# A change to a kernel

A Trainium2 kernel in Tile. Each change is traced through the code before it is run; then its result is given, and at the end why.

## The inputs

From the reference program:

~~~python
D_MODEL = 1024
BATCH = 1
SEQ = 4096
DEPTH = 1
D_G = D_MODEL // 4
N_GROUPS = 5
D_MIX = N_GROUPS * D_G
N_SUB = 4
HEAD_DIM = D_G // N_SUB
CONV_A = 3
CONV_D = 31
CHUNK = 128
POOL_WINDOWS = (2, 4, 8, 16)
MEM_LEN = 256
LN_EPS = 1e-5
DEEPNORM_ALPHA = (2.0 * DEPTH) ** 0.25
DEEPNORM_BETA = (8.0 * DEPTH) ** -0.25
SPLIT_SIZES = (D_G, D_G, D_G, D_G, D_G, D_G, D_G, D_G, D_G, D_MIX)
D_IN = sum(SPLIT_SIZES)
SPLIT_OFFSETS = tuple(int(o) for o in np.cumsum(SPLIT_SIZES)[:-1])
kernel_name = "hybrid_parallel_conv_sgu_pool_conformer_memxattn"
_drawn_inputs = setup_inputs
def setup_inputs(seed: int = 0) -> dict:
    key = jax.random.key(seed)
    ks = jax.random.split(key, 20)
    L = DEPTH
    def nrm(k, shape, scale):
        return jax.random.normal(k, shape, jnp.float32) * scale
    return {
        "x": nrm(ks[0], (BATCH, SEQ, D_MODEL), 1.0),
        "mem": nrm(ks[1], (BATCH, MEM_LEN, D_MODEL), 1.0),
        "w_in": nrm(ks[2], (L, D_MODEL, D_IN), D_MODEL ** -0.5),
        "conv_a_w": nrm(ks[3], (L, CONV_A, D_G), CONV_A ** -0.5),
        "sg_ln_g": 1.0 + nrm(ks[4], (L, D_G), 0.05),
        "sg_ln_b": nrm(ks[5], (L, D_G), 0.05),
        "sg_w": nrm(ks[6], (L, N_SUB, CHUNK, CHUNK), CHUNK ** -0.5),
        "sg_b": 1.0 + nrm(ks[7], (L, N_SUB, CHUNK), 0.1),
        "pool_w": nrm(ks[8], (L, N_SUB, HEAD_DIM, HEAD_DIM), HEAD_DIM ** -0.5),
        "pool_scale": 1.0 + nrm(ks[9], (L, D_G), 0.1),
        "cc_dw_w": nrm(ks[10], (L, CONV_D, D_G), CONV_D ** -0.5),
        "cc_dw_b": nrm(ks[11], (L, D_G), 0.02),
        "cc_ln_g": 1.0 + nrm(ks[12], (L, D_G), 0.05),
        "cc_ln_b": nrm(ks[13], (L, D_G), 0.05),
        "cc_pw_w": nrm(ks[14], (L, D_G, D_G), D_G ** -0.5),
        "w_kv": nrm(ks[15], (L, D_MODEL, 2 * D_G), D_MODEL ** -0.5),
        "w_out": nrm(ks[16], (L, D_MIX, D_MODEL), D_MIX ** -0.5 * DEEPNORM_BETA),
        "ln_g": 1.0 + nrm(ks[17], (L, D_MODEL), 0.05),
        "ln_b": nrm(ks[18], (L, D_MODEL), 0.05),
    }
def setup_inputs(seed=0):
    import zlib
    import numpy as np
    out = dict(_drawn_inputs(seed))
    spreads = {}
    factors = {'mem': 4.291,
     'sg_ln_g': 51.263,
     'sg_ln_b': 44.727,
     'sg_b': 33.235,
     'pool_scale': 22.829,
     'cc_dw_b': 8.0,
     'cc_ln_g': 33.556,
     'cc_ln_b': 30.047,
     'w_kv': 4.183}
    for name, (base, spread) in spreads.items():
        noise = np.random.default_rng([zlib.crc32(name.encode()), seed]).standard_normal(out[name].shape)
        drawn = base * np.exp(spread * noise) if base else spread * noise
        out[name] = __import__('jax').numpy.asarray(drawn.astype(out[name].dtype))
    for name, factor in factors.items():
        out[name] = (out[name] * factor).astype(out[name].dtype)
    return out
~~~

## The kernel

This version passes the check below.

~~~python
import math
from contextlib import ExitStack
import numpy as np
import concourse.bass as bass
import concourse.tile as tile
from concourse import mybir
from concourse.masks import make_identity
from concourse._compat import with_exitstack
F32 = mybir.dt.float32
F32R = mybir.dt.float32r
I32 = mybir.dt.int32
AF = mybir.ActivationFunctionType
ALU = mybir.AluOpType
AX = mybir.AxisListType
P = 128
SEQ = 4096
DM = 1024
NK = DM // P
T = 512
NB = SEQ // T
NC4 = T // P
DG = 256
DMIX = 1280
NKO = DMIX // P
EPS = 1e-5
ALPHA = 2.0 ** 0.25
TAPS = 31
HALO = 30
CH = 16
GC0 = math.sqrt(2.0 / math.pi)
GC1 = 0.044715
M_XA, M_BA, M_CA, M_U, M_V, M_XC, M_DA, M_DG, M_Q = (0, 2, 4, 6, 8, 10, 12, 14, 16)
M_GA, M_GB, M_GC, M_GD, M_GE = (18, 20, 22, 24, 26)
@with_exitstack
def trunk(ctx, tc, a, out):
    nc = tc.nc
    cp = ctx.enter_context(tc.tile_pool(name="cp", bufs=1))
    wp = ctx.enter_context(tc.tile_pool(name="wp", bufs=20))
    xp = ctx.enter_context(tc.tile_pool(name="xp", bufs=11))
    rp = ctx.enter_context(tc.tile_pool(name="rp", bufs=3))
    tp = ctx.enter_context(tc.tile_pool(name="tp", bufs=4))
    sp = ctx.enter_context(tc.tile_pool(name="sp", bufs=4))
    pm = ctx.enter_context(tc.tile_pool(name="pm", bufs=4, space=bass.MemoryType.PSUM))
    pa = ctx.enter_context(tc.tile_pool(name="pa", bufs=4, space=bass.MemoryType.PSUM))
    dp = ctx.enter_context(tc.tile_pool(name="dp", bufs=1, space=bass.MemoryType.DRAM))
    uid = [0]
    def nm(s):
        uid[0] += 1
        return f"{s}_{uid[0]}"
    SLOTS = {"din": 4, "acc": 3, "ln": 4, "gd": 4, "th": 2, "c": 6, "k": 7, "q": 2}
    def tt(tag):
        n = T + 32 if tag in ("din", "c") else T
        return tp.tile([P, n], F32, tag=tag, name=nm(tag), bufs=SLOTS[tag])
    def const(shape, src=None, dt=F32):
        t = cp.tile(shape, dt, name=nm("c"), tag=nm("ct"))
        if src is not None:
            nc.sync.dma_start(out=t, in_=src)
        return t
    def bank(pool, tag):
        return pool.tile([P, T], F32, tag=tag, name=nm(tag))
    def split(src, pool, tag):
        shape = list(src.shape)
        hi = pool.tile(shape, F32R, tag=tag, name=nm("hi"))
        lo = pool.tile(shape, F32R, tag=tag, name=nm("lo"))
        split_to(hi, lo, src)
        return hi, lo
    def split_to(hi, lo, src):
        nc.scalar.copy(out=hi, in_=src)
        nc.vector.tensor_tensor(out=lo, in0=src, in1=hi.bitcast(F32), op=ALU.subtract)
    def rstd_of(dst, var, n, eps):
        x = sp.tile([P, n], F32, tag="nx", name=nm("nx"))
        nc.vector.tensor_scalar(out=x, in0=var, scalar1=float(eps), scalar2=None, op0=ALU.add)
        y = sp.tile([P, n], F32, tag="ny", name=nm("ny"))
        nc.vector.tensor_scalar(out=y.bitcast(I32), in0=x.bitcast(I32), scalar1=-0.5, scalar2=float(0x5F3759DF),
                                op0=ALU.mult, op1=ALU.add)
        for it in range(3):
            s = sp.tile([P, n], F32, tag="na", name=nm("na"))
            nc.vector.tensor_tensor(out=s, in0=y, in1=y, op=ALU.mult)
            b = sp.tile([P, n], F32, tag="nb", name=nm("nb"))
            nc.vector.scalar_tensor_tensor(out=b, in0=s, scalar=-0.5, in1=x, op0=ALU.mult, op1=ALU.mult)
            z = dst if it == 2 else sp.tile([P, n], F32, tag="ny", name=nm("ny"))
            nc.vector.scalar_tensor_tensor(out=z, in0=b, scalar=1.5, in1=y, op0=ALU.add, op1=ALU.mult)
            y = z
    def load_w(m):
        raw = rp.tile([P, NK, P], F32, tag="raw", name=nm("wraw"))
        nc.sync.dma_start(out=raw, in_=a["w_in"][m])
        return split(raw, wp, "w")
    def load_x(b):
        his, los = [], []
        for k in range(0, NK, 2):
            raw = rp.tile([P, 2, T], F32, tag="raw", name=nm("xraw"))
            nc.sync.dma_start(out=raw, in_=a["xT"][:, k:k + 2, b * T:(b + 1) * T])
            hi, lo = split(raw, xp, "x")
            his += [hi[:, 0], hi[:, 1]]
            los += [lo[:, 0], lo[:, 1]]
        return his, los
    def inproj(w, x):
        whi, wlo = w
        xhi, xlo = x
        ps = bank(pm, "mm")
        for k in range(NK):
            nc.tensor.matmul(out=ps, lhsT=whi[:, k], rhs=xlo[k], start=(k == 0), stop=False)
            nc.tensor.matmul(out=ps, lhsT=wlo[:, k], rhs=xhi[k], start=False, stop=False)
            nc.tensor.matmul(out=ps, lhsT=whi[:, k], rhs=xhi[k], start=False, stop=(k == NK - 1))
        return ps
    h = [dp.tile([NKO, P, T], F32, tag=f"h{b}", name=f"h{b}") for b in range(NB)]
    ident = const([P, P])
    make_identity(nc, ident)
    def load_first():
        raw = rp.tile([P, NK, P], F32, tag="raw", name=nm("wraw"))
        w = [wp.tile([P, NK, P], F32R, tag="w", name=nm("w")) for _ in range(2)]
        his, los = [], []
        def half(k4):
            sl = slice(k4, k4 + 4)
            nc.sync.dma_start(out=raw[:, sl], in_=a["w_in"][M_DG, :, sl])
            split_to(w[0][:, sl], w[1][:, sl], raw[:, sl])
        half(0)
        for k in range(NK):
            if k == 4:
                half(4)
            if k % 2 == 0:
                hi, lo = (xp.tile([P, 2, T], F32R, tag="x", name=nm("x")) for _ in range(2))
            xr = tt("k" if k < 6 else "q")
            nc.sync.dma_start(out=xr, in_=a["xT"][:, k, :T])
            his.append(hi[:, k % 2])
            los.append(lo[:, k % 2])
            split_to(his[k], los[k], xr)
        return tuple(w), (his, los)
    PH_DA = [M_DG, M_DA, M_DG + 1, M_DA + 1, M_GD, M_GD + 1, M_XA, M_CA, M_BA, M_GA]
    PH_EB = [M_Q, M_V, M_V + 1, M_Q + 1, M_GE, M_U, M_GE + 1, M_U + 1, M_GB, M_GB + 1]
    PH_AC = [M_XA + 1, M_CA + 1, M_BA + 1, M_GA + 1, M_GC, M_GC + 1]
    def start(phase, first=None):
        w0, x = first or (load_w(phase[0]), load_x(0))
        w = {phase[0]: w0}
        for m in phase[1:]:
            w[m] = load_w(m)
        return w, x
    at_start = start(PH_DA, load_first())
    dww = const([P, 2, TAPS], a["dw_w"])
    caw = const([P, 2, 3], a["conv_a"])
    dwb1 = const([P, 2], a["dw_b"])
    dwb = const([P, 2])
    nc.vector.tensor_scalar(out=dwb, in0=dwb1, scalar1=2.0, scalar2=None, op0=ALU.mult)
    dlg = const([P, 2], a["cc_g"])
    dlb = const([P, 2], a["cc_b"])
    wpw = tt("k")[:, :2 * DG].rearrange("p (k n) -> p k n", k=2)
    nc.sync.dma_start(out=wpw, in_=a["pw"])
    cmask = const([P, 2], a["pool_mask"])
    cinv = const([P, 2], a["pool_inv"])
    ccnt = const([P, 2, CH], a["pool_cnt"])
    def pool_weights():
        bd = tt("c")[:, :2 * P].rearrange("p (i c) -> p i c", i=2)
        nc.vector.memset(bd, 0.0)
        for g in range(4):
            i, j = divmod(g, 2)
            nc.sync.dma_start(out=bd[64 * j:64 * j + 64, i, 64 * j:64 * j + 64], in_=a["pool_w"][g])
        sc = tt("c")[:, :DG]
        nc.sync.dma_start(out=sc, in_=a["pool_scale"])
        res = []
        for i in range(2):
            wt = rp.tile([P, NK, P], F32, tag="raw", name=nm("wct"))
            nc.sync.dma_start(out=wt, in_=a["w_cT"][i])
            wf = rp.tile([P, NK, P], F32, tag="raw", name=nm("wcf"))
            for k4 in range(0, NK, 4):
                ps = bank(pa, "ax").rearrange("p (k c) -> p k c", k=4)
                for k in range(4):
                    nc.tensor.matmul(out=ps[:, k], lhsT=wt[:, k4 + k], rhs=bd[:, i], start=True, stop=True)
                nc.vector.tensor_tensor(
                    out=wf[:, k4:k4 + 4], in0=ps,
                    in1=sc[:, None, P * i:P * i + P].broadcast_to([P, 4, P]), op=ALU.mult)
            res.append(split(wf, wp, "w"))
        return res
    halo = {}
    def keep(key, src):
        t = sp.tile([P, src.shape[1]], F32, tag=f"h{key[0]}", name=nm("hl"))
        nc.gpsimd.tensor_copy(out=t, in_=src)
        halo[key] = t
    def begin(b, key, dst):
        if b == 0:
            nc.gpsimd.memset(dst, 0.0)
        else:
            nc.gpsimd.tensor_copy(out=dst, in_=halo[key])
    def d_in(b, i, w, x):
        pg = inproj(w[M_DG + i], x)
        th = tt("th")
        nc.scalar.activation(out=th[:, :T], in_=pg, func=AF.Tanh, scale=0.5)
        pd = inproj(w[M_DA + i], x)
        din = tt("din")
        begin(b, ("d", i), din[:, :HALO])
        nc.vector.scalar_tensor_tensor(out=din[:, HALO:HALO + T], in0=th[:, :T], scalar=1.0, in1=pd,
                                       op0=ALU.add, op1=ALU.mult)
        keep(("d", i), din[:, T:T + HALO])
        return din
    def d_conv(din, i):
        acc = tt("acc")[:, :T]
        nc.scalar.activation(out=acc, in_=din[:, 0:T], func=AF.Identity, bias=dwb[:, i:i + 1],
                             scale=dww[:, i, 0:1])
        for k in range(1, TAPS):
            nc.vector.scalar_tensor_tensor(out=acc, in0=din[:, k:k + T], scalar=dww[:, i, k:k + 1],
                                           in1=acc, op0=ALU.mult, op1=ALU.add)
        return acc
    def gate(ps, tag):
        g = tt(tag)[:, :T]
        nc.scalar.activation(out=g, in_=ps, func=AF.Silu)
        return g
    def pooling(b, i, w, x):
        px = inproj(w[M_XC + i], x)
        xw = tt("c")
        begin(b, ("c", i), xw[:, :CH])
        nc.scalar.copy(out=xw[:, CH:CH + T], in_=px)
        keep(("c", i), xw[:, T:T + CH])
        s = xw
        shifts = (1, 2) if i == 0 else (1, 2, 4, 8)
        need = sum(shifts)
        end = CH + T
        for n, d in enumerate(shifts):
            need -= d
            st = CH - need
            r = tt("c")
            if n == len(shifts) - 1:
                nc.vector.scalar_tensor_tensor(out=r[:, st:end], in0=s[:, st - d:end - d],
                                               scalar=cmask[:, i:i + 1], in1=s[:, st:end],
                                               op0=ALU.mult, op1=ALU.add)
            else:
                nc.vector.tensor_tensor(out=r[:, st:end], in0=s[:, st:end], in1=s[:, st - d:end - d],
                                        op=ALU.add)
            s = r
        y = tt("c")[:, :T]
        nc.vector.scalar_tensor_tensor(out=y, in0=s[:, CH:end], scalar=cinv[:, i:i + 1],
                                       in1=xw[:, CH:end], op0=ALU.mult, op1=ALU.subtract)
        if b == 0:
            q = tt("c")
            nc.vector.tensor_tensor(out=q[:, :CH], in0=s[:, CH:2 * CH], in1=ccnt[:, i], op=ALU.mult)
            nc.vector.tensor_tensor(out=y[:, :CH], in0=q[:, :CH], in1=xw[:, CH:2 * CH], op=ALU.subtract)
        g = gate(inproj(w[M_GC + i], x), "c")
        nc.vector.tensor_tensor(out=y, in0=y, in1=g, op=ALU.mult)
        nc.sync.dma_start(out=h[b][4 + i], in_=y)
    def stats(toks):
        mv = sp.tile([P, NC4, 2], F32, tag="mv", name=nm("mv"))
        for c in range(NC4):
            st = sp.tile([P, 6], F32, tag="st", name=nm("st"))
            nc.vector.bn_stats(out=st, in_=toks[c])
            nc.vector.bn_aggr(out=mv[:, c], in_=st)
        rs = sp.tile([P, NC4], F32, tag="rs", name=nm("rs"))
        rstd_of(rs, mv[:, :, 1], NC4, 4.0 * EPS)
        return mv, rs
    def token_norm(srcs):
        toks = []
        for c2 in range(2):
            ps = bank(pa, "ax").rearrange("p (c n) -> p c n", c=2)
            for c in range(2):
                for i in range(2):
                    nc.tensor.transpose(out=ps[:, c, P * i:P * i + P],
                                        in_=srcs[i][:, (2 * c2 + c) * P:(2 * c2 + c + 1) * P], identity=ident)
                toks.append(ps[:, c])
        mv, rs = stats(toks)
        nb = sp.tile([P, NC4], F32, tag="nmr", name=nm("nmr"))
        nc.vector.scalar_tensor_tensor(out=nb, in0=mv[:, :, 0], scalar=-1.0, in1=rs, op0=ALU.mult, op1=ALU.mult)
        norms = []
        for c in range(NC4):
            if c % 2 == 0:
                n = tt("ln")[:, :T].rearrange("p (c n) -> p c n", c=2)
            nc.scalar.activation(out=n[:, c % 2], in_=toks[c], func=AF.Identity, bias=nb[:, c:c + 1],
                                 scale=rs[:, c:c + 1])
            norms.append(n[:, c % 2])
        return norms
    def d_out(b, norms, gd):
        zs = []
        for i in range(2):
            ps = bank(pa, "ax")
            for c in range(NC4):
                nc.tensor.transpose(out=ps[:, P * c:P * c + P], in_=norms[c][:, P * i:P * i + P],
                                    identity=ident)
            z = tt("ln")[:, :T]
            nc.scalar.activation(out=z, in_=ps, func=AF.Silu, bias=dlb[:, i:i + 1], scale=dlg[:, i:i + 1])
            zs.append(z)
        for i in range(2):
            ps = bank(pa, "ax")
            for k in range(2):
                nc.tensor.matmul(out=ps, lhsT=wpw[:, k, P * i:P * i + P], rhs=zs[k], start=(k == 0), stop=(k == 1))
            y = tt("ln")[:, :T]
            nc.vector.tensor_tensor(out=y, in0=ps, in1=gd[i], op=ALU.mult)
            nc.sync.dma_start(out=h[b][6 + i], in_=y)
    sgg = const([P, 2])
    def setup_eb():
        k1, k2 = ([tt("k").rearrange("p (j m) -> p j m", j=2).bitcast(F32R) for _ in range(2)] for _ in range(2))
        vm = tt("k")[:, :T].rearrange("p (i m) -> p i m", i=2)
        wT = tt("k")[:, :T].rearrange("p (h t) -> p h t", h=4)
        sgc = tt("k")[:, :DG].rearrange("p (i t) -> p i t", i=2)
        pk = [bank(pa, "ax") for _ in range(2)]
        pv = [bank(pa, "ax") for _ in range(2)]
        for k in range(NK):
            wk = tt("c")[:, :T]
            nc.sync.dma_start(out=wk, in_=a["w_kv"][k])
            mt = tt("c")[:, :256]
            nc.sync.dma_start(out=mt, in_=a["memT"][k])
            for i in range(2):
                nc.tensor.matmul(out=pk[i][:, :256], lhsT=wk[:, P * i:P * i + P], rhs=mt,
                                 start=(k == 0), stop=(k == NK - 1))
                nc.tensor.matmul(out=pv[i][:, :256], lhsT=mt[:, P * i:P * i + P], rhs=wk[:, 256:512],
                                 start=(k == 0), stop=(k == NK - 1))
        for i in range(2):
            nc.vector.memset(k2[i][64:].bitcast(F32), 0.0)
            for j in range(2):
                src = pk[i][64 * j:64 * j + 64, :256]
                for d in (0, 64):
                    nc.scalar.mul(out=k1[i][d:d + 64, j], in_=src, mul=0.125)
                nc.vector.scalar_tensor_tensor(out=k2[i][:64, j], in0=src, scalar=0.125,
                                               in1=k1[i][:64, j].bitcast(F32), op0=ALU.mult, op1=ALU.subtract)
            nc.scalar.mul(out=vm[:, i], in_=pv[i][:, :256], mul=0.5)
        raw = tt("c")[:, :T].rearrange("p (h t) -> p h t", h=4)
        nc.sync.dma_start(out=raw, in_=a["sg_wT"])
        nc.gpsimd.affine_select(out=wT, in_=raw, pattern=[[0, 4], [1, P]], compare_op=ALU.is_ge, fill=0.0,
                                base=0, channel_multiplier=-1)
        g0 = sp.tile([P, 2], F32, tag="g0", name="g0")
        nc.sync.dma_start(out=g0, in_=a["sg_g"])
        nc.vector.tensor_scalar(out=sgg, in0=g0, scalar1=0.25, scalar2=None, op0=ALU.mult)
        bb = tt("c")[:, :DG]
        nc.sync.dma_start(out=bb, in_=a["sg_b_bc"])
        bs = tt("c")[:, :DG].rearrange("p (i t) -> p i t", i=2)
        nc.sync.dma_start(out=bs, in_=a["sg_bs"])
        ps = bank(pa, "ax")
        for i in range(2):
            for j in range(2):
                g = 2 * i + j
                nc.tensor.matmul(out=ps[64 * j:64 * j + 64, P * i:P * i + P], lhsT=bb[:, 64 * g:64 * g + 64],
                                 rhs=wT[:, g], start=True, stop=True)
        s = tt("c")[:, :DG].rearrange("p (i t) -> p i t", i=2)
        nc.vector.tensor_tensor(out=s, in0=ps[:, :DG].rearrange("p (i t) -> p i t", i=2), in1=bs, op=ALU.add)
        nc.vector.tensor_scalar(out=sgc, in0=s, scalar1=0.25, scalar2=None, op0=ALU.mult)
        return (k1, k2), vm, wT, sgc
    def gelu2(ps):
        sq = tt("th")[:, :T]
        nc.scalar.activation(out=sq, in_=ps, func=AF.Square)
        z = tt("th")[:, :T]
        nc.vector.scalar_tensor_tensor(out=z, in0=sq, scalar=1.0 / GC1, in1=ps, op0=ALU.add, op1=ALU.mult)
        t = tt("th")[:, :T]
        nc.scalar.activation(out=t, in_=z, func=AF.Tanh, scale=GC0 * GC1)
        r = tt("din")[:, :T]
        nc.vector.scalar_tensor_tensor(out=r, in0=t, scalar=1.0, in1=ps, op0=ALU.add, op1=ALU.mult)
        return r
    def silu2(ps):
        t = tt("th")[:, :T]
        nc.scalar.activation(out=t, in_=ps, func=AF.Tanh, scale=0.5)
        r = tt("gd")[:, :T]
        nc.vector.scalar_tensor_tensor(out=r, in0=t, scalar=1.0, in1=ps, op0=ALU.add, op1=ALU.mult)
        return r
    def queries(i, w, x):
        pq = inproj(w[M_Q + i], x)
        qs = []
        for j in range(2):
            q = tt("q").bitcast(F32R)
            src = pq[64 * j:64 * j + 64]
            nc.scalar.copy(out=q[:64], in_=src)
            nc.vector.tensor_tensor(out=q[64:], in0=src, in1=q[:64].bitcast(F32), op=ALU.subtract)
            qs.append(q)
        return qs
    def softmax(i, qs, kk):
        pn = [[None] * NC4 for _ in range(2)]
        for c2 in range(2):
            sc = [bank(pa, "ax").rearrange("p (c m) -> p c m", c=2) for _ in range(2)]
            for c in range(2):
                t0 = (2 * c2 + c) * P
                for j in range(2):
                    for r, k in enumerate(kk):
                        nc.tensor.matmul(out=sc[j][:, c], lhsT=qs[j][:, t0:t0 + P], rhs=k[i][:, j],
                                         start=(r == 0), stop=(r == 1))
            for j in range(2):
                mx = sp.tile([P, 2], F32, tag="mx", name=nm("mx"))
                nc.vector.tensor_reduce(out=mx, in_=sc[j], axis=AX.X, op=ALU.max, negate=True)
                e = tt("c")[:, :T].rearrange("p (c m) -> p c m", c=2)
                su = sp.tile([P, 2], F32, tag="su", name=nm("su"))
                for c in range(2):
                    nc.scalar.activation(out=e[:, c], in_=sc[j][:, c], func=AF.Exp, bias=mx[:, c:c + 1],
                                         accum_out=su[:, c:c + 1])
                ri = sp.tile([P, 2], F32, tag="ri", name=nm("ri"))
                nc.vector.reciprocal(out=ri, in_=su)
                for c in range(2):
                    nc.vector.tensor_scalar(out=e[:, c], in0=e[:, c], scalar1=ri[:, c:c + 1], scalar2=None,
                                            op0=ALU.mult)
                    pn[j][2 * c2 + c] = e[:, c]
        return pn
    def values(b, i, pn, vm, w, x):
        po = bank(pa, "ax")
        for j in range(2):
            for mc in range(2):
                pt = bank(pa, "ax")
                for c in range(NC4):
                    nc.tensor.transpose(out=pt[:, P * c:P * c + P], in_=pn[j][c][:, P * mc:P * mc + P],
                                        identity=ident)
                pT = tt("acc")[:, :T]
                nc.scalar.copy(out=pT, in_=pt)
                g = 2 * i + j
                nc.tensor.matmul(out=po[64 * j:64 * j + 64], lhsT=vm[:, mc, 64 * g:64 * g + 64], rhs=pT,
                                 start=(mc == 0), stop=(mc == 1))
        g = silu2(inproj(w[M_GE + i], x))
        y = tt("ln")[:, :T]
        nc.vector.tensor_tensor(out=y, in0=po, in1=g, op=ALU.mult)
        nc.sync.dma_start(out=h[b][8 + i], in_=y)
    def inproj_tok(w, x, c2):
        xhi, xlo = x
        ps = bank(pm, "mm")
        for c in range(2):
            t0 = (2 * c2 + c) * P
            for k in range(NK):
                whi, wlo = w[M_V + k // 4]
                whi, wlo = (v.rearrange("p (k n) m -> p k (n m)", n=2)[:, k % 4] for v in (whi, wlo))
                for l, r in ((xlo, whi), (xhi, wlo), (xhi, whi)):
                    nc.tensor.matmul(out=ps[:, DG * c:DG * c + DG], lhsT=l[k][:, t0:t0 + P], rhs=r,
                                     start=(k == 0 and l is xlo), stop=(k == NK - 1 and l is xhi and r is whi))
        return ps
    def normed(vs):
        mv, rs = stats(vs)
        for c in range(NC4):
            nc.vector.tensor_scalar(out=vs[c], in0=vs[c], scalar1=mv[:, c, 0:1], scalar2=rs[:, c:c + 1],
                                    op0=ALU.subtract, op1=ALU.mult)
        return vs
    def mixing(b, vn, ug, wT, sgc):
        for i in range(2):
            ps = bank(pa, "ax")
            for c in range(NC4):
                for j in range(2):
                    g = 2 * i + j
                    nc.tensor.matmul(out=ps[64 * j:64 * j + 64, P * c:P * c + P],
                                     lhsT=vn[c][:, 64 * g:64 * g + 64], rhs=wT[:, g], start=True, stop=True)
            y = tt("ln")[:, :T]
            nc.vector.scalar_tensor_tensor(
                out=y.rearrange("p (c t) -> p c t", c=NC4), in0=ps.rearrange("p (c t) -> p c t", c=NC4),
                scalar=sgg[:, i:i + 1], in1=sgc[:, i:i + 1].broadcast_to([P, NC4, P]), op0=ALU.mult, op1=ALU.add)
            nc.vector.tensor_tensor(out=y, in0=y, in1=ug[i], op=ALU.mult)
            nc.sync.dma_start(out=h[b][2 + i], in_=y)
    def phase_eb(w, x, consts, ahead):
        kk, vm, wT, sgc = consts
        for b in range(NB):
            vs, us = [], []
            def v_of(c2):
                v = gelu2(inproj_tok(w, x, c2))
                vs.extend([v[:, :DG], v[:, DG:]])
            q0 = queries(0, w, x)
            v_of(0)
            p0 = softmax(0, q0, kk)
            v_of(1)
            vn = normed(vs)
            q1 = queries(1, w, x)
            values(b, 0, p0, vm, w, x)
            p1 = softmax(1, q1, kk)
            us = [gelu2(inproj(w[M_U], x))]
            values(b, 1, p1, vm, w, x)
            us.append(gelu2(inproj(w[M_U + 1], x)))
            ug = []
            for i in range(2):
                g = silu2(inproj(w[M_GB + i], x))
                nc.gpsimd.tensor_tensor(out=g, in0=g, in1=us[i], op=ALU.mult)
                ug.append(g)
            if b < NB - 1:
                x = load_x(b + 1)
            else:
                got = ahead()
            mixing(b, vn, ug, wT, sgc)
        return got
    def short_conv(b, i, w, x):
        xs = tt("c")[:, :T]
        nc.scalar.copy(out=xs, in_=inproj(w[M_XA + i], x))
        pca = inproj(w[M_CA + i], x)
        pr = tt("c")
        begin(b, ("a", i), pr[:, :2])
        nc.vector.tensor_tensor(out=pr[:, 2:2 + T], in0=pca, in1=xs, op=ALU.mult)
        keep(("a", i), pr[:, T:T + 2])
        acc = tt("c")[:, :T]
        nc.scalar.activation(out=acc, in_=pr[:, 0:T], func=AF.Copy, scale=caw[:, i, 0:1])
        for k in (1, 2):
            nc.vector.scalar_tensor_tensor(out=acc, in0=pr[:, k:k + T], scalar=caw[:, i, k:k + 1],
                                           in1=acc, op0=ALU.mult, op1=ALU.add)
        pba = inproj(w[M_BA + i], x)
        y = tt("c")[:, :T]
        nc.vector.tensor_tensor(out=y, in0=pba, in1=acc, op=ALU.mult)
        g = gate(inproj(w[M_GA + i], x), "c")
        nc.vector.tensor_tensor(out=y, in0=y, in1=g, op=ALU.mult)
        nc.sync.dma_start(out=h[b][i], in_=y)
    def phase_da(w, x, ahead):
        tail = None
        for b in range(NB):
            dins = [d_in(b, i, w, x) for i in range(2)]
            if tail is not None:
                norms = token_norm(tail[0])
            gd = [gate(inproj(w[M_GD + i], x), "gd") for i in range(2)]
            short_conv(b, 0, w, x)
            if tail is not None:
                d_out(b - 1, norms, tail[1])
            if b < NB - 1:
                x = load_x(b + 1)
            else:
                got = ahead()
            tail = ([d_conv(dins[i], i) for i in range(2)], gd)
        d_out(NB - 1, token_norm(tail[0]), tail[1])
        return got
    def phase_ac(w, x, ahead):
        for b in range(NB):
            short_conv(b, 1, w, x)
            for i in range(2):
                pooling(b, i, w, x)
            if b < NB - 1:
                x = load_x(b + 1)
            else:
                got = ahead()
        return got
    def load_out():
        wo = []
        for k in range(NKO):
            raw = rp.tile([P, DM], F32, tag="raw", name=nm("woraw"))
            nc.sync.dma_start(out=raw, in_=a["w_out"][k])
            wo.append(split(raw, wp, "w"))
        return wo
    def load_h(b):
        hh = []
        for k in range(0, NKO, 2):
            raw = rp.tile([P, 2, T], F32, tag="raw", name=nm("hraw"))
            nc.sync.dma_start(out=raw, in_=h[b][k:k + 2].rearrange("k p t -> p k t"))
            if k < 4:
                hi, lo = split(raw, xp, "x")
                hh += [(hi[:, 0], lo[:, 0]), (hi[:, 1], lo[:, 1])]
            else:
                for j in range(2):
                    hi, lo = (tt(("din", "ln", "gd")[k // 2 - 2])[:, :T].bitcast(F32R) for _ in range(2))
                    split_to(hi, lo, raw[:, j])
                    hh.append((hi, lo))
        return hh
    def to_eb():
        return *start(PH_EB), setup_eb()
    def to_ac():
        w, x = start(PH_AC)
        w[M_XC], w[M_XC + 1] = pool_weights()
        return w, x
    w, x, consts = phase_da(*at_start, to_eb)
    w, x = phase_eb(w, x, consts, to_ac)
    wo = phase_ac(w, x, load_out)
    lng, lnb = ([tt("k")[:, :T] for _ in range(2)] for _ in range(2))
    for n in range(2):
        nc.sync.dma_start(out=lng[n], in_=a["ln_g"][:, T * n:T * n + T])
        nc.sync.dma_start(out=lnb[n], in_=a["ln_b"][:, T * n:T * n + T])
    hn = load_h(0)
    for b in range(NB):
        hh = hn
        for c in range(NC4):
            r0 = b * T + c * P
            if c == 2 and b < NB - 1:
                hn = load_h(b + 1)
            r = [tt("c")[:, :T] for _ in range(2)]
            for n in range(2):
                nc.sync.dma_start(out=r[n], in_=a["x"][r0:r0 + P, T * n:T * n + T])
            st = sp.tile([P, 2, 6], F32, tag="st2", name=nm("st2"))
            ps = [bank(pm, "mm") for _ in range(2)]
            steps = [(n, k) for k in range(NKO) for n in range(2)]
            if r0 == SEQ - P:
                steps.sort()
            for n, k in steps:
                hi, lo = hh[k]
                whi, wlo = wo[k]
                for l, ww in ((lo, whi), (hi, wlo), (hi, whi)):
                    nc.tensor.matmul(out=ps[n], lhsT=l[:, P * c:P * c + P], rhs=ww[:, T * n:T * n + T],
                                     start=(k == 0 and l is lo), stop=(k == NKO - 1 and ww is whi and l is hi))
            for n in range(2):
                nc.vector.scalar_tensor_tensor(out=r[n], in0=r[n], scalar=ALPHA, in1=ps[n],
                                               op0=ALU.mult, op1=ALU.add)
                nc.vector.bn_stats(out=st[:, n], in_=r[n])
            mv = sp.tile([P, 2], F32, tag="mv2", name=nm("mv2"))
            nc.vector.bn_aggr(out=mv, in_=st)
            rs = sp.tile([P, 1], F32, tag="rs2", name=nm("rs2"))
            rstd_of(rs, mv[:, 1:2], 1, EPS)
            for n in range(2):
                nc.vector.scalar_tensor_tensor(out=r[n], in0=r[n], scalar=mv[:, 0:1], in1=lng[n],
                                               op0=ALU.subtract, op1=ALU.mult)
                nc.vector.scalar_tensor_tensor(out=r[n], in0=r[n], scalar=rs, in1=lnb[n],
                                               op0=ALU.mult, op1=ALU.add)
                nc.sync.dma_start(out=out[r0:r0 + P, T * n:T * n + T], in_=r[n])
def _layout(i):
    c = np.ascontiguousarray
    f = {k: np.asarray(v) for k, v in i.items()}
    def ch(v, n=2):
        return c(v.reshape(n, P).T)
    w_in = f["w_in"][0]
    wt = c(w_in.reshape(NK, P, 28, P).transpose(2, 1, 0, 3))
    wt[M_V:M_V + 2] = w_in[:, M_V * P:M_V * P + DG].reshape(2, 4, P, 2, P).transpose(0, 2, 1, 3, 4).reshape(2, P, NK, P)
    cols = np.arange(P)
    win = np.zeros((2, P), np.int64)
    win[0] = np.where(cols < 64, 2, 4)
    win[1] = np.where(cols < 64, 8, 16)
    t1 = np.arange(1, CH + 1)
    arrays = {
        "x": c(f["x"][0]),
        "xT": c(f["x"][0].T.reshape(NK, P, SEQ).transpose(1, 0, 2)),
        "w_in": wt,
        "w_cT": c(w_in[:, M_XC * P:M_XC * P + DG].T.reshape(2, P, NK, P)),
        "w_out": c(f["w_out"][0].reshape(NKO, P, DM)),
        "w_kv": c(f["w_kv"][0].reshape(NK, P, 512)),
        "memT": c(f["mem"][0].T.reshape(NK, P, 256)),
        "dw_w": c(f["cc_dw_w"][0].T.reshape(2, P, TAPS).transpose(1, 0, 2)),
        "dw_b": ch(f["cc_dw_b"][0]),
        "cc_g": ch(f["cc_ln_g"][0]),
        "cc_b": ch(f["cc_ln_b"][0]),
        "pw": c(f["cc_pw_w"][0].reshape(2, P, DG).transpose(1, 0, 2)),
        "pool_w": c(f["pool_w"][0]),
        "pool_scale": c(np.broadcast_to(f["pool_scale"][0], (P, DG))),
        "pool_mask": c((win > 2 * (1 + 3 * np.arange(2))[:, None]).astype(np.float32).T),
        "pool_inv": c((1.0 / win).astype(np.float32).T),
        "pool_cnt": c((1.0 / np.minimum(t1[None, None, :], win[:, :, None])).astype(np.float32).transpose(1, 0, 2)),
        "sg_wT": c(f["sg_w"][0].transpose(2, 0, 1)),
        "sg_g": ch(f["sg_ln_g"][0]),
        "sg_b_bc": c(np.broadcast_to(f["sg_ln_b"][0], (P, DG))),
        "sg_bs": c(np.repeat(f["sg_b"][0].reshape(2, 2, P).transpose(1, 0, 2), 64, axis=0)),
        "conv_a": c(f["conv_a_w"][0].T.reshape(2, P, 3).transpose(1, 0, 2)),
        "ln_g": c(np.broadcast_to(f["ln_g"][0], (P, DM))),
        "ln_b": c(np.broadcast_to(f["ln_b"][0], (P, DM))),
    }
    return arrays
def kernel(**inputs):
    import concourse.bacc as _bacc
    from concourse.bass_utils import run_bass_kernel_spmd as _run
    nc = _bacc.Bacc("TRN2", target_bir_lowering=False, num_devices=1)
    arrays = {f"in_{k}": v for k, v in _layout(inputs).items()}
    aps = {k[3:]: nc.dram_tensor(k, v.shape, mybir.dt.from_np(v.dtype), kind="ExternalInput").ap()
           for k, v in arrays.items()}
    out = nc.dram_tensor("out", (SEQ, DM), F32, kind="ExternalOutput").ap()
    with tile.TileContext(nc) as tc:
        trunk(tc, aps, out)
    r = _run(nc, [arrays], core_ids=[0])
    return r.results[0]["out"].reshape(1, SEQ, DM)
~~~

## The check

Each version is built for the chip and then run in the instruction-level simulator with its race detector on. The run must end, and the outputs must be finite and agree with the reference within bounds. A version can fail by a data race, a semaphore race, a deadlock, NaN or inf, wrong values, a read of memory that it has not written, or a refusal by the build. The simulator fills memory that was never written with NaN and refuses most reads of bytes that still belong to an earlier tile. Tile gives a tile its slot at its first write; tiles of one tag take their slots in the order in which the code first writes them, while other ready work may be reordered; a deadlock over slots is found when the kernel is built. The race detector takes semaphore waits and drains, with what follows from them, as order. Queue order serves between TensorE's matmuls and transposes, except in the row-tile case below; on another engine it does not order a compute instruction's write after an earlier compute instruction's read, whatever the distance. It also counts as data races, when nothing orders them, two engines on one PSUM bank and 32-partition quadrant, reads included; two matmuls from different row tiles of one tiling mode into one bank and quadrant; and two Pool instructions in which different Q7 cores both read or both write the same 16 partitions, the cores being counted from each operand's start partition. A wait on an engine's compute instruction covers its earlier compute instructions. Most reads of SBUF or PSUM bytes last written under another tensor's name are refused, padding included.

## Change 1, to the kernel above

~~~diff
--- before.py
+++ after.py
@@ -143,8 +143,10 @@
     nc.vector.tensor_scalar(out=dwb, in0=dwb1, scalar1=2.0, scalar2=None, op0=ALU.mult)
     dlg = const([P, 2], a["cc_g"])
     dlb = const([P, 2], a["cc_b"])
-    wpw = tt("k")[:, :2 * DG].rearrange("p (k n) -> p k n", k=2)
-    nc.sync.dma_start(out=wpw, in_=a["pw"])
+    wpw0, wpw1, wpw2 = (tt("k").rearrange("p (k n) -> p k n", k=2) for _ in range(3))
+    nc.sync.dma_start(out=wpw0, in_=a["pw"])
+    wpw = wpw1.bitcast(F32R), wpw2.bitcast(F32R)
+    split_to(*wpw, wpw0)
     cmask = const([P, 2], a["pool_mask"])
     cinv = const([P, 2], a["pool_inv"])
     ccnt = const([P, 2, CH], a["pool_cnt"])
@@ -273,11 +275,19 @@
                                     identity=ident)
             z = tt("ln")[:, :T]
             nc.scalar.activation(out=z, in_=ps, func=AF.Silu, bias=dlb[:, i:i + 1], scale=dlg[:, i:i + 1])
-            zs.append(z)
+            zhi, zlo = (tt("k").bitcast(F32R) for _ in range(2))
+            nc.scalar.copy(out=zhi, in_=z)
+            nc.gpsimd.tensor_tensor(out=zlo, in0=z, in1=zhi.bitcast(F32), op=ALU.subtract)
+            zs.append((zhi, zlo))
+        whi, wlo = wpw
         for i in range(2):
             ps = bank(pa, "ax")
+            sl = slice(P * i, P * i + P)
             for k in range(2):
-                nc.tensor.matmul(out=ps, lhsT=wpw[:, k, P * i:P * i + P], rhs=zs[k], start=(k == 0), stop=(k == 1))
+                zhi, zlo = zs[k]
+                nc.tensor.matmul(out=ps, lhsT=wlo[:, k, sl], rhs=zhi, start=(k == 0), stop=False)
+                nc.tensor.matmul(out=ps, lhsT=whi[:, k, sl], rhs=zhi, start=False, stop=False)
+                nc.tensor.matmul(out=ps, lhsT=whi[:, k, sl], rhs=zlo, start=False, stop=(k == 1))
             y = tt("ln")[:, :T]
             nc.vector.tensor_tensor(out=y, in0=ps, in1=gd[i], op=ALU.mult)
             nc.sync.dma_start(out=h[b][6 + i], in_=y)
@@ -440,9 +450,9 @@
             v_of(0)
             p0 = softmax(0, q0, kk)
             v_of(1)
-            vn = normed(vs)
             q1 = queries(1, w, x)
             values(b, 0, p0, vm, w, x)
+            vn = normed(vs)
             p1 = softmax(1, q1, kk)
             us = [gelu2(inproj(w[M_U], x))]
             values(b, 1, p1, vm, w, x)
~~~

### Trace

1. Hunks in diff order.
 - Weights: `wpw` was one `k` tile. It becomes three: `wpw0` (raw, DMA), and `wpw1`, `wpw2` as F32R hi/lo, filled by `split_to`.
 - `d_out`: each `z` gains two `k` tiles `zhi`, `zlo`, written on ScalarE and Pool. Each `ax` bank takes six F32R matmuls in place of two F32 ones.
 - `phase_eb`: `normed(vs)` moves from before `queries(1, ...)` to after `values(b, 0, ...)`. It touches the `din` tiles and the `mv`, `st`, `rs` and `n*` tags.

2. Shapes in the weights hunk. `tt("k")` has n = T = 512, because only `din` and `c` get T + 32. Rearranged with k=2 it gives [128, 2, 256], which matches `a["pw"]` at [128, 2, 256]. `split_to` runs `nc.scalar.copy(out=hi, in_=src)` and then a VectorE subtract. Every byte of `wpw1` and `wpw2` is therefore written under those names before `d_out` reads it. The shapes are in order.

3. Slots of `k` at start-up. `"k": 7`. `load_first` writes six `k` tiles (`"k" if k < 6 else "q"`), and then come `wpw0`, `wpw1`, `wpw2`. Tile 7 takes the last free slot, and tiles 8 and 9 take slots of `xr` tiles. Those are read only by `split_to`, which depends on nothing later, so they free. `wpw0` is dead after its own split. From then on `wpw1` and `wpw2` hold two slots until the last `d_out`, and five are free.

4. `d_out` operands. `nc.gpsimd.tensor_tensor(out=zlo, in0=z, in1=zhi.bitcast(F32), op=ALU.subtract)` has all its operands in SBUF (`ln` and `k` tiles), so the Trainium skill's rule on PSUM that GpSimd cannot touch it is kept. Each Pool core handles the same 16 partitions in every operand, since all start at partition 0. The matmuls are F32R on both sides, K = 128, N = 512, one 2 KiB bank. `start` is true only for the first of the six and `stop` only for the last. The three products lo·hi, hi·hi and hi·lo give the intended sum.

5. `d_out` slots in ordinary trips. Blocks 0 to 6 are drained by `d_out(b - 1, norms, tail[1])` in trips 1 to 7. Each needs four `k` tiles: `zhi`, `zlo` for i = 0 and for i = 1. With two weight tiles that is 2 + 4 = 6 of 7. The next call's first tile takes the seventh, and the others take slots freed by the previous call's matmuls. Trip 1 and trip 4 both run through, and trip 7 handles block 6 in the same way.

6. The last trip, b = 7. The code's order is `short_conv`, `d_out(6)`, then `got = ahead()`, then `tail = ([d_conv...], gd)`, and after the loop `d_out(NB - 1, token_norm(tail[0]), tail[1])`. Here `ahead` is `to_eb`, which returns `*start(PH_EB), setup_eb()`. `setup_eb` thus comes before the last `d_out` in code order. Does `setup_eb` use `k`?

7. It does. `k1, k2 = ([tt("k")...` gives four tiles, and `vm`, `wT`, `sgc` give three more: seven in all. First writes come in this order: `k2[0]` (memset), `k1[0]`, `vm` (at the end of the i = 0 trip), `k2[1]`, `k1[1]`, `wT` (`affine_select`), `sgc` (the last `tensor_scalar`). All seven are returned as `consts`. `softmax`, `values` and `mixing` read them through all eight blocks of `phase_eb`, so none is released before that phase ends.

8. Count before the change: one `wpw` plus seven is eight tiles for seven slots. Only `sgc`, the last, must wait for `wpw`. The final `d_out` then used no `k` tile. Its `ax` and `ln` tiles do not need `sgc`, because the bank feeding `sgc` is read out into `s`, a `c` tile, first. `wpw` was released and `sgc` went ahead.

9. Count after the change. `wpw1` and `wpw2` are still live, because the matmuls of `d_out(7)` read them. The `zhi`/`zlo` tiles of `d_out(6)` free when its matmuls finish. Five slots are then available and go to `k2[0]`, `k1[0]`, `vm`, `k2[1]`, `k1[1]`. `wT` is the sixth and waits for a release.

10. Who can release a slot for `wT`? The five tiles just placed are released only after `phase_eb`, whose `values` also needs `vm` and whose `mixing` needs `wT` and `sgc`. The other two slots are `wpw1` and `wpw2`, released after `d_out(7)`. Its matmuls take `rhs=zhi`, and that `zhi` is a `k` tile first written after `wT` and `sgc` in the code, hence queued behind them in the tag. The cycle is: `wT` waits for `wpw`, `wpw` for the matmuls of `d_out(7)`, those for `zhi`, and `zhi` for its turn behind `wT`.

11. Could other ready work be reordered to break it? Instructions outside the tag may move, but first writes within `k` keep code order, so `zhi` cannot overtake `wT`. Could a release of `wpw1` alone serve? Both halves are read up to the i = 1 matmuls (`whi` and `wlo` for each `sl`), so neither frees before `zhi` exists. The cycle holds on every schedule.

12. The moved `normed`. `vs` are halves of two `din` tiles written by `gelu2`. `us` adds two more, making four of four. `values(b, 0, ...)` uses `acc`, `th`, `gd`, `ln` and no `din`, and `vn` is first read in `mixing`, after the new place. The in-place VectorE writes follow `stats` on the same tiles, with dependencies tracked by Tile. This move costs nothing.

13. Weighing. The numerics, operands and moved call all close. The certain fault is the `k` tag at the turn from `phase_da` to `phase_eb`: seven lasting tiles are requested while two weight tiles wait for a `d_out` that itself needs four later `k` tiles. A deadlock over slots is to be expected when the kernel is built, ahead of any simulated value.

Verdict before the run: it deadlocks (chance of passing: 3 in 100).

### Result

The version deadlocked.

~~~text
DeadlockException: Deadlock detected!
Tile k_640_3872 (needed by I-3960, InstTensorScalarAffineSelect from kernel.py::323) is waiting for a slot of tag 'k' of pool 'tp' (bufs=7); all of that tag's slots are held by k_62_210, k_635_3867, k_636_3868, k_637_3869, k_638_3870, k_639_3871, k_63_211.
Tile q_736_4365 (needed by I-4366, InstTensorCopy from kernel.py::364) is waiting for a slot of tag 'q' of pool 'tp' (bufs=2); all of that tag's slots are held by q_703_4160, q_704_4163.
Tile gd_812_4693 (needed by I-4694, InstTensorScalarPtr from kernel.py::356) is waiting for a slot of tag 'gd' of pool 'tp' (bufs=4); all of that tag's slots are held by gd_568_3595, gd_570_3622, gd_749_4431, gd_803_4628.
Tile lo_951_5376 (needed by I-5378, InstTensorTensor from kernel.py::69) is waiting for a slot of tag 'x' of pool 'xp' (bufs=11); all of that tag's slots are held by hi_817_4728, hi_820_4734, hi_823_4740, hi_826_4746, hi_947_5369, hi_950_5375, lo_818_4729, lo_821_4735, lo_824_4741, lo_827_4747, lo_948_5370.
Tile xraw_1076_6008 (needed by I-6009, InstDMACopy from kernel.py::92) is waiting for a slot of tag 'raw' of pool 'rp' (bufs=3); all of that tag's slots are held by xraw_949_5373, xraw_952_5379, xraw_955_5385.
Tile mm_835_4807 (needed by I-4808, InstMatmult from kernel.py::419) is waiting for a slot of tag 'mm' of pool 'pm' (bufs=4); all of that tag's slots are held by mm_735_4340, mm_810_4666, mm_813_4696, mm_832_4776.
If the tiles on a line above must be live at the same time, raise bufs= for their tag or give some of them another tag.
  line 634, in kernel: with tile.TileContext(nc) as tc:
~~~

## Trying a fix

Step 10 found it: `k_640_3872` is `wT`, waiting for a seventh-plus-one `k` slot. `k_62_210` and `k_63_211` are `wpw1` and `wpw2`; `k_635_3867` to `k_639_3871` are `k1`, `k2` and `vm`. Weights and `zhi`/`zlo` must both leave `k`.

~~~diff
--- before.py
+++ after.py
@@ -144,7 +144,8 @@
     dlg = const([P, 2], a["cc_g"])
     dlb = const([P, 2], a["cc_b"])
-    wpw0, wpw1, wpw2 = (tt("k").rearrange("p (k n) -> p k n", k=2) for _ in range(3))
+    wpw0 = tt("k").rearrange("p (k n) -> p k n", k=2)
+    wpx = xp.tile([P, 2, 2, DG], F32R, tag="x", name=nm("wpx"))
     nc.sync.dma_start(out=wpw0, in_=a["pw"])
-    wpw = wpw1.bitcast(F32R), wpw2.bitcast(F32R)
+    wpw = wpx[:, 0], wpx[:, 1]
     split_to(*wpw, wpw0)
     cmask = const([P, 2], a["pool_mask"])
@@ -276,5 +277,5 @@
             z = tt("ln")[:, :T]
             nc.scalar.activation(out=z, in_=ps, func=AF.Silu, bias=dlb[:, i:i + 1], scale=dlg[:, i:i + 1])
-            zhi, zlo = (tt("k").bitcast(F32R) for _ in range(2))
+            zhi, zlo = (tt("c")[:, :T].bitcast(F32R) for _ in range(2))
             nc.scalar.copy(out=zhi, in_=z)
             nc.gpsimd.tensor_tensor(out=zlo, in0=z, in1=zhi.bitcast(F32), op=ALU.subtract)
~~~

`k` keeps only the short-lived `wpw0`, so all seven lasting tiles of `setup_eb` find slots, and its `ax` and `c` tiles clear before the last `d_out`. The weights take one of eleven `x` slots, leaving ten for the eight tiles of a block. `zhi`/`zlo` take four of six `c` slots when that tag is otherwise drained. No space is added. The remaining risk is a fault hidden until now, such as Pool's F32R output or the moved `normed`. Chance of passing: 88 in 100.

The patched version passed the check.

The pass confirms that the lock is gone and that Pool's F32R subtract and the moved `normed` hold in this check; the patched version was not run on a chip. The patch cures the fault and keeps the whole change. It gives up one of three spare `x` slots during `phase_da`. "Weights and `zhi`/`zlo` must both leave `k`" is too strong: one of the weight pair could stay, with only `sgc` waiting. Nor must `c` be otherwise drained when `zhi`/`zlo` take their slots: earlier `c` tiles, such as those of `short_conv` and `setup_eb`, may still be live, and it is enough that they free without needing `zhi` or `zlo`. No run tested either move alone.

## Why change 1 failed

The deciding rule, that tiles of one tag are first written in code order, comes from the check's description: a tile that would lead to a release cannot overtake one that waits for it. Before the change, one `wpw` plus the seven tiles of `setup_eb` left only `sgc` waiting, and the closing `d_out` took no `k` tile, so it could always finish and free that slot.

On a chip. The build stops while the instructions are being ordered, so no program exists and nothing reaches a chip.

The trace in hindsight. Steps 9 and 10 decided it and hold: five of seven slots go to lasting tiles, two stay with the weight pair, and `zhi` is queued behind `wT`. Step 8 rightly named what kept the earlier kernel safe. The patched version keeps the moved `normed` of step 12, the Pool subtract of step 4 and the F32R matmuls, so what those steps say of them stood up in this check. Steps 7 and 10 put some releases slightly late: `k1[0]` and `k2[0]` are last read by `softmax(0, ...)` in block 7, before `phase_eb` ends. The cycle is unchanged, because `mixing` needs `wT` in every block before that one.

To carry over. When a function called before a phase has drained takes long-lived tiles from a tag, count that tag's live tiles at the handover in first-write order. If they outnumber its slots, check that whatever must free a slot for a waiting tile does not itself need a later tile of the same tag.
